# Moving the adaptive-modulation matvecs of layer 1 from the feed-forward halves into the mixing block, and onto VectorE alone

A Trainium2 kernel in Tile, reviewed for correctness before it was run.

## The reference

~~~python
import jax
import jax.numpy as jnp
from jax import lax
import numpy as np
D_MODEL = 1024
BATCH = 1
SEQ = 256
DEPTH = 2
GRID_W = 64
CTX_LEN = 256
M_HEADS = 4
M_HEAD_DIM = 256
M_WIDTH = M_HEADS * M_HEAD_DIM
M_CHUNK = 64
M_CONV = 3
A_HEADS = 8
A_NOPE = 128
A_ROPE = 64
A_VDIM = 128
A_QRANK = 384
A_KVRANK = 256
A_QBLOCK = 128
AXIS_ROT = A_ROPE // 2
ROPE_THETA = 10000.0
D_FF = 2816
N_BRANCH = 2
N_MOD = 9
EPS = 1e-6
IN_GROUPS = (('m_q', M_WIDTH), ('m_k', M_WIDTH), ('m_v', M_WIDTH), ('m_o', M_WIDTH), ('m_gate', 4 * M_HEADS), ('a_cq', A_QRANK), ('a_ckv', A_KVRANK), ('a_kr', A_ROPE), ('br_gate', N_BRANCH * D_MODEL))
IN_WIDTH = 4 * M_WIDTH + 4 * M_HEADS + A_QRANK + A_KVRANK + A_ROPE + N_BRANCH * D_MODEL
ALL_GROUPS = ('m_q', 'm_k', 'm_v', 'm_o', 'm_gate', 'a_cq', 'a_ckv', 'a_kr', 'br_gate')
CTX_KV_GROUPS = ('m_k', 'm_v', 'm_gate', 'a_ckv', 'a_kr')
kernel_name = 'hybrid_mlstm_mla_macaron_dit'
def _rmsnorm(x, g):
    xf = x.astype(jnp.float32)
    y = xf * lax.rsqrt(jnp.mean(xf * xf, axis=-1, keepdims=True) + EPS)
    return (y * g.astype(jnp.float32)).astype(x.dtype)
def _modulate(h, shift, scale):
    return h * (1 + scale) + shift
def _swiglu(h, w_up, w_dn):
    a, b = jnp.split(h @ w_up, 2, axis=-1)
    return (jax.nn.silu(a) * b) @ w_dn
def _short_conv(x, w):
    pad = M_CONV // 2
    T = x.shape[1]
    xp = jnp.pad(x, ((0, 0), (pad, pad), (0, 0)))
    return sum(xp[:, i:i + T] * w[i] for i in range(M_CONV))
def _project(h, w_in, names):
    sizes = dict(IN_GROUPS)
    offs, o = {}, 0
    for name, n in IN_GROUPS:
        offs[name] = o
        o += n
    w = w_in if names == ALL_GROUPS else jnp.concatenate([w_in[:, offs[k]:offs[k] + sizes[k]] for k in names], axis=1)
    z = h @ w
    cuts = np.cumsum([sizes[k] for k in names])[:-1].tolist()
    return dict(zip(names, jnp.split(z, cuts, axis=-1)))
def _rope_tables(row, col):
    inv = ROPE_THETA ** (-jnp.arange(0, AXIS_ROT, 2, dtype=jnp.float32) / AXIS_ROT)
    ang = jnp.concatenate([row[:, None] * inv, col[:, None] * inv], axis=-1)
    return jnp.cos(ang), jnp.sin(ang)
def _rope(x, cos, sin):
    xr = x.astype(jnp.float32).reshape(*x.shape[:-1], A_ROPE // 2, 2)
    x1, x2 = xr[..., 0], xr[..., 1]
    c, s = cos[:, None, :], sin[:, None, :]
    out = jnp.stack([x1 * c - x2 * s, x1 * s + x2 * c], axis=-1)
    return out.reshape(x.shape).astype(x.dtype)
def _mlstm_kvg(z, p):
    B, T = z['m_k'].shape[:2]
    k = jax.nn.silu(_short_conv(z['m_k'], p['w_conv'][:, M_WIDTH:])).reshape(B, T, M_HEADS, M_HEAD_DIM)
    v = z['m_v'].reshape(B, T, M_HEADS, M_HEAD_DIM)
    g = (z['m_gate'] + p['b_gate']).reshape(B, T, 2, 2, M_HEADS)
    return k, v, g
def _mlstm_q(z, p):
    B, T = z['m_q'].shape[:2]
    q = jax.nn.silu(_short_conv(z['m_q'], p['w_conv'][:, :M_WIDTH])) * (M_HEAD_DIM ** -0.5)
    return q.reshape(B, T, M_HEADS, M_HEAD_DIM)
def _mlstm_scan(k, v, ig, fg, state, q=None):
    B, T, H, dh = k.shape
    nc = T // M_CHUNK
    def chunks(a):
        a = a.astype(jnp.float32).reshape(B, nc, M_CHUNK, H, *a.shape[3:])
        return jnp.moveaxis(a, (1, 3), (0, 2))
    xs = (chunks(k), chunks(v), chunks(ig), chunks(jax.nn.log_sigmoid(fg.astype(jnp.float32))))
    if q is not None:
        xs = xs + (chunks(q),)
    tri = jnp.tril(jnp.ones((M_CHUNK, M_CHUNK), dtype=bool))
    def body(carry, xc):
        C, n, m = carry
        kc, vc, ic, lc = xc[:4]
        b = jnp.cumsum(lc, axis=-1)
        bL = b[..., -1]
        end_log = bL[..., None] - b + ic
        m_new = jnp.maximum(bL + m, jnp.max(end_log, axis=-1))
        a_state = jnp.exp(bL + m - m_new)
        w_end = jnp.exp(end_log - m_new[..., None])
        C_new = a_state[..., None, None] * C + jnp.einsum('bhs,bhsk,bhsv->bhkv', w_end, kc, vc)
        n_new = a_state[..., None] * n + jnp.einsum('bhs,bhsk->bhk', w_end, kc)
        new = (C_new, n_new, m_new)
        if q is None:
            return new, None
        qc = xc[4]
        dlog = jnp.where(tri, b[..., :, None] - b[..., None, :] + ic[..., None, :], -jnp.inf)
        inter = b + m[..., None]
        mj = jnp.maximum(inter, jnp.max(dlog, axis=-1))
        s = jnp.einsum('bhjd,bhsd->bhjs', qc, kc) * jnp.exp(dlog - mj[..., None])
        e_inter = jnp.exp(inter - mj)
        num = s @ vc + e_inter[..., None] * (qc @ C)
        den = jnp.sum(s, axis=-1) + e_inter * jnp.einsum('bhjk,bhk->bhj', qc, n)
        h = num / jnp.maximum(jnp.abs(den), jnp.exp(-mj))[..., None]
        return new, h
    state, hs = lax.scan(body, state, xs)
    if q is None:
        return state, None
    return state, jnp.moveaxis(hs, (0, 2), (1, 3)).reshape(B, T, H, dh)
def _identity(a):
    return a
def _flip(a):
    return a[:, ::-1]
def _mlstm_out(h, z, p):
    B, T = h.shape[:2]
    hn = _rmsnorm(h, p['g_mh'].reshape(M_HEADS, M_HEAD_DIM)).astype(z['m_o'].dtype).reshape(B, T, M_WIDTH)
    return jax.nn.sigmoid(z['m_o']) * hn
def _mla_kv(z, p, cos, sin):
    B, T = z['a_ckv'].shape[:2]
    kv = (_rmsnorm(z['a_ckv'], p['g_kva']) @ p['w_ukv']).reshape(B, T, A_HEADS, A_NOPE + A_VDIM)
    k_nope, v = kv[..., :A_NOPE], kv[..., A_NOPE:]
    k_rope = z['a_kr'][:, :, None, :]
    if cos is not None:
        k_rope = _rope(k_rope, cos, sin)
    k = jnp.concatenate([k_nope, jnp.broadcast_to(k_rope, (B, T, A_HEADS, A_ROPE))], axis=-1)
    return k, v
def _mla_q(z, p, cos, sin):
    B, T = z['a_cq'].shape[:2]
    q = (_rmsnorm(z['a_cq'], p['g_qa']) @ p['w_uq']).reshape(B, T, A_HEADS, A_NOPE + A_ROPE)
    q_nope, q_rope = q[..., :A_NOPE], q[..., A_NOPE:]
    if cos is not None:
        q_rope = _rope(q_rope, cos, sin)
    return jnp.concatenate([q_nope, q_rope], axis=-1)
def _attend(q, k, v):
    B, T, H, dqk = q.shape
    blk = min(A_QBLOCK, T)
    nb = T // blk
    scale = dqk ** -0.5
    qb = jnp.moveaxis(q.reshape(B, nb, blk, H, dqk), 1, 0)
    def one(qi):
        s = jnp.einsum('bqhd,bkhd->bhqk', qi, k).astype(jnp.float32) * scale
        pr = jax.nn.softmax(s, axis=-1).astype(v.dtype)
        return jnp.einsum('bhqk,bkhd->bqhd', pr, v)
    o = lax.map(one, qb)
    return jnp.moveaxis(o, 0, 1).reshape(B, T, H * v.shape[-1])
def _merge(hm, ha, z, p):
    g_m, g_a = jnp.split(jax.nn.sigmoid(z['br_gate']), N_BRANCH, axis=-1)
    return (g_m * (hm @ p['w_bm']) + g_a * (ha @ p['w_ba'])) @ p['w_out']
def _token_mix(hc, hx, p, cos, sin, ctx_out):
    zc = _project(hc, p['w_in'], ALL_GROUPS if ctx_out else CTX_KV_GROUPS)
    zx = _project(hx, p['w_in'], ALL_GROUPS)
    B = hx.shape[0]
    kc, vc, gc = _mlstm_kvg(zc, p)
    kx, vx, gx = _mlstm_kvg(zx, p)
    qc = _mlstm_q(zc, p) if ctx_out else None
    qx = _mlstm_q(zx, p)
    state0 = (jnp.zeros((B, M_HEADS, M_HEAD_DIM, M_HEAD_DIM), jnp.float32), jnp.zeros((B, M_HEADS, M_HEAD_DIM), jnp.float32), jnp.zeros((B, M_HEADS), jnp.float32))
    h_ctx, h_lat = 0.0, 0.0
    for d in range(2):
        f = _identity if d == 0 else _flip
        st_c, hcd = _mlstm_scan(f(kc), f(vc), f(gc[:, :, d, 0]), f(gc[:, :, d, 1]), state0, None if qc is None else f(qc))
        _, hxd = _mlstm_scan(f(kx), f(vx), f(gx[:, :, d, 0]), f(gx[:, :, d, 1]), st_c, f(qx))
        h_lat = h_lat + f(hxd)
        if ctx_out:
            h_ctx = h_ctx + f(hcd)
    k_c, v_c = _mla_kv(zc, p, None, None)
    k_x, v_x = _mla_kv(zx, p, cos, sin)
    a_lat = _attend(_mla_q(zx, p, cos, sin), jnp.concatenate([k_c, k_x], axis=1), jnp.concatenate([v_c, v_x], axis=1))
    y_lat = _merge(_mlstm_out(h_lat, zx, p), a_lat, zx, p)
    if not ctx_out:
        return None, y_lat
    a_ctx = _attend(_mla_q(zc, p, None, None), k_c, v_c)
    y_ctx = _merge(_mlstm_out(h_ctx, zc, p), a_ctx, zc, p)
    return y_ctx, y_lat
def setup_inputs(seed: int = 0) -> dict:
    key = jax.random.key(seed)
    ks = jax.random.split(key, 32)
    L, D = DEPTH, D_MODEL
    def nrm(k, shape, s):
        return s * jax.random.normal(k, shape, jnp.float32)
    def gain(k, shape):
        return 1.0 + 0.05 * jax.random.normal(k, shape, jnp.float32)
    ib = nrm(ks[20], (L, 2, M_HEADS), 0.1)
    fb = 3.0 + 3.0 * jax.random.uniform(ks[21], (L, 2, M_HEADS), jnp.float32)
    b_gate = jnp.stack([ib, fb], axis=2).reshape(L, 4 * M_HEADS)
    return {
        'x': nrm(ks[0], (BATCH, SEQ, D), 1.0),
        'c': nrm(ks[1], (BATCH, D), 1.0),
        'ctx': nrm(ks[2], (BATCH, CTX_LEN, D), 1.0),
        'c_ctx': nrm(ks[3], (D,), 1.0),
        'w_ada': nrm(ks[4], (L, D, N_MOD * D), 0.5 * D ** -0.5),
        'b_ada': nrm(ks[5], (L, N_MOD * D), 0.02),
        'g_n1': gain(ks[6], (L, D)),
        'g_n2': gain(ks[7], (L, D)),
        'g_n3': gain(ks[8], (L, D)),
        'w_ff1_up': nrm(ks[9], (L, D, 2 * D_FF), D ** -0.5),
        'w_ff1_dn': nrm(ks[10], (L, D_FF, D), D_FF ** -0.5),
        'w_ff2_up': nrm(ks[11], (L, D, 2 * D_FF), D ** -0.5),
        'w_ff2_dn': nrm(ks[12], (L, D_FF, D), D_FF ** -0.5),
        'w_in': nrm(ks[13], (L, D, IN_WIDTH), D ** -0.5),
        'b_gate': b_gate,
        'w_conv': nrm(ks[14], (L, M_CONV, 2 * M_WIDTH), M_CONV ** -0.5),
        'g_mh': gain(ks[15], (L, M_WIDTH)),
        'g_qa': gain(ks[16], (L, A_QRANK)),
        'g_kva': gain(ks[17], (L, A_KVRANK)),
        'w_uq': nrm(ks[18], (L, A_QRANK, A_HEADS * (A_NOPE + A_ROPE)), A_QRANK ** -0.5),
        'w_ukv': nrm(ks[19], (L, A_KVRANK, A_HEADS * (A_NOPE + A_VDIM)), A_KVRANK ** -0.5),
        'w_bm': nrm(ks[22], (L, M_WIDTH, D), M_WIDTH ** -0.5),
        'w_ba': nrm(ks[23], (L, A_HEADS * A_VDIM, D), (A_HEADS * A_VDIM) ** -0.5),
        'w_out': nrm(ks[24], (L, D, D), D ** -0.5),
        'g_final': gain(ks[25], (D,)),
    }
def reference(x, c, ctx, c_ctx, w_ada, b_ada, g_n1, g_n2, g_n3, w_ff1_up, w_ff1_dn, w_ff2_up, w_ff2_dn, w_in, b_gate, w_conv, g_mh, g_qa, g_kva, w_uq, w_ukv, w_bm, w_ba, w_out, g_final):
    S = x.shape[1]
    ROWS = S // GRID_W
    row = jnp.repeat(jnp.arange(ROWS, dtype=jnp.float32), GRID_W)
    col = jnp.tile(jnp.arange(GRID_W, dtype=jnp.float32), ROWS)
    cos, sin = _rope_tables(row, col)
    for l in range(DEPTH):
        last = l == DEPTH - 1
        p = {'w_in': w_in[l], 'b_gate': b_gate[l], 'w_conv': w_conv[l], 'g_mh': g_mh[l], 'g_qa': g_qa[l], 'g_kva': g_kva[l], 'w_uq': w_uq[l], 'w_ukv': w_ukv[l], 'w_bm': w_bm[l], 'w_ba': w_ba[l], 'w_out': w_out[l]}
        mx = [m[:, None, :] for m in jnp.split(jax.nn.silu(c) @ w_ada[l] + b_ada[l], N_MOD, axis=-1)]
        mc = jnp.split(jax.nn.silu(c_ctx) @ w_ada[l] + b_ada[l], N_MOD, axis=-1)
        x = x + 0.5 * mx[2] * _swiglu(_modulate(_rmsnorm(x, g_n1[l]), mx[0], mx[1]), w_ff1_up[l], w_ff1_dn[l])
        ctx = ctx + 0.5 * mc[2] * _swiglu(_modulate(_rmsnorm(ctx, g_n1[l]), mc[0], mc[1]), w_ff1_up[l], w_ff1_dn[l])
        y_ctx, y_lat = _token_mix(_modulate(_rmsnorm(ctx, g_n2[l]), mc[3], mc[4]), _modulate(_rmsnorm(x, g_n2[l]), mx[3], mx[4]), p, cos, sin, not last)
        x = x + mx[5] * y_lat
        x = x + 0.5 * mx[8] * _swiglu(_modulate(_rmsnorm(x, g_n3[l]), mx[6], mx[7]), w_ff2_up[l], w_ff2_dn[l])
        if not last:
            ctx = ctx + mc[5] * y_ctx
            ctx = ctx + 0.5 * mc[8] * _swiglu(_modulate(_rmsnorm(ctx, g_n3[l]), mc[6], mc[7]), w_ff2_up[l], w_ff2_dn[l])
    return _rmsnorm(x, g_final)
_drawn_inputs = setup_inputs
def setup_inputs(seed=0):
    import zlib
    import numpy as np
    out = dict(_drawn_inputs(seed))
    spreads = {}
    factors = {'g_n1': 5.148,
     'g_n2': 8.0,
     'g_n3': 5.458,
     'g_mh': 8.0,
     'g_qa': 8.0,
     'g_kva': 8.0,
     'w_uq': 2.687}
    for name, (base, spread) in spreads.items():
        noise = np.random.default_rng([zlib.crc32(name.encode()), seed]).standard_normal(out[name].shape)
        drawn = base * np.exp(spread * noise) if base else spread * noise
        out[name] = jnp.asarray(drawn.astype(out[name].dtype))
    for name, factor in factors.items():
        out[name] = (out[name] * factor).astype(out[name].dtype)
    return out
~~~

## The kernel before

This version passed the check below.

Parts that the change does not touch are left out, as marked.

~~~python
from itertools import chain, groupby
from contextlib import ExitStack, nullcontext
import numpy as np
import concourse.bass as bass
from concourse import mybir
F32 = mybir.dt.float32
F32R = mybir.dt.float32r
I32 = mybir.dt.int32
AF = mybir.ActivationFunctionType
ALU = mybir.AluOpType
AX = mybir.AxisListType
PSUM = bass.MemoryType.PSUM
P = 128
D = 1024
KB = D // P
T = 512
HALF = 256
DEPTH = 2
NH = 4
HD = 256
AH = 8
NOPE = 128
ROPE = 64
QR = 384
KVR = 256
DFF = 2816
FB = DFF // P
CH = FB // 2
NMOD = 9
EPS = 1e-6
GRID_W = 64
THETA = 10000.0
UW = 1024
CTX = slice(0, HALF)
LAT = slice(HALF, T)
MAGIC = 3072.0
RSQRT_BITS = float(0x5F3759DF)
AHEAD = 150
AHEAD_S = 110
SEVEN = ((0, 1), (1, 0))
FIRST = 4
STEPS = (FB - FIRST) // 2
CHUNKS = ((4, 1), (0, 4), (0, 4))
WB = 4
STB = 6
FEED = ((2, 10.5), (5, 10))
SLOW = (3, 2)
EARLY = 2
SOON = 40
TAIL = 2
START = ((4, 4), (4, 4))
MARKS = (7, 7, 7, 7, 7, 7)
BEHIND = {5: 2, 7: 10}
PLAIN = (0, 0, 0, 1, 1, 1, 1, 0)
ROOM = (((1, 2, 2), (2, 4, 4), (3, 4, 4), (4, 4, 6), (4, 4, 8)), ((2, 4, 4), (2, 4, 8), (3, 4, 8), (4, 4, 8), (4, 4, 8)))
GATES = [32 * d + 64 * k + h for d in range(2) for k in range(2) for h in range(4)]
SEL = [0, 1, 2, 3, 32, 33, 34, 35]
def _columns():
    cols, n = {}, 0
    def add(key, width):
        nonlocal n
        cols[key] = n
        n += width
    add("g_final", 8)
    add("cond", 16)
    for l in range(DEPTH):
        for name in ("g_n1", "g_n2", "g_n3", "g_mh"):
            add((name, l), 8)
        add(("b_ada", l), 72)
        add(("w_conv", l), 48)
        add(("g_qa", l), 3)
# ... lines 72 to 74 left out
COLS, NCOL = _columns()
# ... lines 76 to 125 left out
UNITS, NUNIT = _unit_index()
ADA = {g: 8 * i for i, g in enumerate([(0, g) for g in range(2, NMOD)] + [(1, g) for g in range(NMOD)])}
DN_SPLIT = ((0, 6), (6, CH))
def body(ctx, tc, A):
# ... lines 130 to 133 left out
    cp = ctx.enter_context(tc.tile_pool(name="const", bufs=1))
    wp = ctx.enter_context(tc.tile_pool(name="wp", bufs=3))
    ap_ = ctx.enter_context(tc.tile_pool(name="ap", bufs=54))
    sp = ctx.enter_context(tc.tile_pool(name="sp", bufs=4))
    pp = ctx.enter_context(tc.tile_pool(name="pp", bufs=8, space=PSUM))
    V, S, G, TE = nc.vector, nc.scalar, nc.gpsimd, nc.tensor
    def act(dt=F32, name="a"):
        return ap_.tile([P, 516], dt, tag="act", name=name)
    def psum(name="ps"):
        return pp.tile([P, 512], F32, tag="ps", name=name)
    hh = cp.tile([P, KB, T], F32R, name="hh")
    hl = cp.tile([P, KB, T], F32R, name="hl")
    vecs = cp.tile([P, NCOL], F32, name="vecs")
    consts = cp.tile([P, 2 * P + 2 * HALF], F32, name="consts")
# ... lines 148 to 151 left out
    dp = ctx.enter_context(tc.tile_pool(name="dram", bufs=1, space=bass.MemoryType.DRAM))
    aside = dp.tile([P, KB, T], F32, name="aside")
# ... lines 154 to 163 left out
    ones = cp.tile([P, P], F32, name="ones")
# ... lines 165 to 167 left out
    epsc = cp.tile([P, 1], F32, name="epsc")
    G.memset(epsc, EPS)
    sel_s = cp.tile([100, 8], F32, name="sel_s")
    sel = cp.tile([100, 8], F32R, name="sel")
    spread = cp.tile([P, P], F32, name="spread")
    zo = cp.tile([P, 2, 4], F32, name="zo")
    G.memset(zo, 0.0)
    G.memset(zo[:, :, 0:1], 1.0)
    gmh = cp.tile([P, DEPTH, KB], F32, name="gmh")
# ... lines 177 to 182 left out
    def pair(n):
# ... lines 184 to 186 left out
        return act(F32R, "hi")[:, :n], act(F32R, "lo")[:, :n]
    def split(src, n, hi_lo=None, scale=None):
        hi, lo = pair(n) if hi_lo is None else hi_lo
        if scale is None:
            S.activation(hi, src, AF.Copy)
            V.tensor_tensor(lo, src, hi.bitcast(F32), ALU.subtract)
        else:
            S.activation(hi, src, AF.Copy, scale=scale)
            V.scalar_tensor_tensor(lo, src, scale, hi.bitcast(F32), ALU.mult, ALU.subtract)
        return hi, lo
    ahead = [1]
    behind = []
    gates = []
    def load(dst, src):
        with tc.issue_after(behind.pop(0)) if behind else nullcontext():
            nc.sync.dma_start(dst, src)
    def unit(key, n, kb):
        with tc.high_priority(offset=ahead[0]):
            st = wp.tile([P, UW], F32, tag="st", name="st", bufs=STB)
            load(st[:, :n], wall[UNITS[key], :, :n])
            hi = wp.tile([P, UW], F32R, tag="wh", name="wh", bufs=WB)
            lo = wp.tile([P, UW], F32R, tag="wl", name="wl", bufs=WB)
            a, v = gates.pop(0) if gates else (None, None)
            with tc.issue_after(a) if a else nullcontext():
                S.activation(hi[:, :n], st[:, :n], AF.Copy)
            with tc.issue_after(v) if v else nullcontext():
                V.tensor_tensor(lo[:, :n], st[:, :n], hi[:, :n].bitcast(F32), ALU.subtract)
# ... lines 214 to 229 left out
    def mmu(parts, keys, n, kb, rhs, flip=False, turns=True):
        k0, nk = 0, len(rhs)
        for key in keys:
# ... lines 233 to 236 left out
            for _, group in groupby(order, lambda t: t[0] if turns else 0):
                for k, i in group:
# ... lines 239 to 243 left out
                    else:
                        a, al = a[:, sl], al[:, sl]
                    first, final_ = fresh and k0 + k == 0, end and k0 + k == nk - 1
                    TE.matmul(ps, a, b, start=first, stop=False)
                    TE.matmul(ps, a, bl, start=False, stop=False)
                    TE.matmul(ps, al, b, start=False, stop=final_)
                yield
            k0 += kb
    def run(gen):
        for _ in gen:
            pass
# ... lines 255 to 263 left out
    def tanh_half(out, src):
        held[0] = "tanh"
        S.activation(out, src, AF.Tanh, scale=0.5)
    def silu2(out, src):
        tanh_half(out, src)
        V.scalar_tensor_tensor(out, out, 1.0, src, ALU.add, ALU.mult)
    mods = {}
    mhalf = cp.tile([P, 2, 72], F32, name="mhalf")
    for l in range(DEPTH):
        for s in range(2):
            mods[l, s] = cp.tile([P, 72], F32, name=f"mod{l}{s}")
    def silu_rows():
        res = {}
        for s in range(2):
            for q in range(2):
                v = act(F32, "cb")[:, :512]
                load(v, cc.partition_broadcast(P)[:, s, q * 512 : (q + 1) * 512])
                res[s, q] = act(F32, "cs")[:, :512]
                silu2(res[s, q], v)
        return res
    def ada_first():
        scp = cp.tile([P, KB, 4], F32R, name="scp")
        sc3 = sc.rearrange("p (k s) -> p k s", s=2)
        split(sc3, 16, (scp[:, :, 0:2], scp[:, :, 2:4]))
        bias = cp.tile([P, 16], F32, name="bias")
# ... lines 289 to 311 left out
                    TE.transpose(pt[:, c : c + 4], row[0:4, j * P : (j + 1) * P], ident[0:4, 0:4])
            p4 = pt[:, 0:64].rearrange("p (t s) -> p t s", s=4)
            for s in (1, 0):
                m = mods[0, s]
                V.tensor_tensor(m[:, 0:16], p4[:, :, s], bias, ALU.add)
                V.tensor_tensor(m[:, 0:16], p4[:, :, 2 + s], m[:, 0:16], ALU.add)
                V.tensor_tensor(m[:, 8:16], m[:, 8:16], vecs[:, gn : gn + 8], ALU.mult)
    def ada_load(l, g, j):
        sts = []
        for q in range(2):
            st = act(F32, "ada")[:, :512]
            (nc.sync if l else nc.gpsimd).dma_start(st, ada[ADA[l, g] + j, :, q * 512 : (q + 1) * 512])
            sts.append(st)
        return sts
    def ada_block(cb, l, g, j, sts):
        t = g * 8 + j
        streams = (0, 1) if l < DEPTH - 1 or g < 5 else (1,)
        for q, st in enumerate(sts):
            for s in streams:
                o = st if s == streams[-1] else act(F32, "junk")[:, :512]
                dst = mhalf[:, s, t : t + 1] if q else mods[l, s][:, t : t + 1]
                if l and s != streams[-1]:
                    G.tensor_tensor(o, st, cb[s, q], ALU.mult)
                    S.activation(o, o, AF.Copy, scale=0.5, accum_out=dst)
                else:
                    V.scalar_tensor_tensor(o, st, 0.5, cb[s, q], ALU.mult, ALU.mult, accum_out=dst)
    def ada_group_end(l, g):
        streams = (0, 1) if l < DEPTH - 1 or g < 5 else (1,)
        c = COLS["b_ada", l] + g * 8
        for s in streams:
            m = mods[l, s][:, g * 8 : g * 8 + 8]
            V.tensor_tensor(m, m, mhalf[:, s, g * 8 : g * 8 + 8], ALU.add)
            V.tensor_tensor(m, m, vecs[:, c : c + 8], ALU.add)
            if g % 3 == 1:
                gn = COLS[("g_n1", "g_n2", "g_n3")[g // 3], l]
                V.scalar_tensor_tensor(m, m, 1.0, vecs[:, gn : gn + 8], ALU.add, ALU.mult)
            elif g in (2, 8):
                V.tensor_scalar(m, m, 0.5, None, ALU.mult)
    class Ada:
        def __init__(self, l, groups, ahead):
            self.todo = [(l, g, j) for g in groups for j in range(8)]
            self.n, self.done, self.loaded, self.ahead = len(self.todo), 0, [], ahead
            self.cb = None
        def load(self, upto):
            while len(self.loaded) < min(upto, self.n):
                self.loaded.append(ada_load(*self.todo[len(self.loaded)]))
        def run(self, frac):
            if self.cb is None:
                self.cb = silu_rows()
            while self.done < min(self.n, round(frac * self.n)):
                self.load(self.done + self.ahead)
                l, g, j = self.todo[self.done]
                ada_block(self.cb, l, g, j, self.loaded[self.done])
                if j == 7:
                    ada_group_end(l, g)
                self.done += 1
            self.load(self.done + self.ahead)
    def mod(l, s, g, j):
        return mods[l, s][:, g * 8 + j : g * 8 + j + 1]
    def newton(r, ss, n, width, t=None):
        t = act(F32, "nw")[:, :n] if t is None else t
        V.scalar_tensor_tensor(t, ss, width * EPS, r, ALU.add, ALU.mult)
        V.scalar_tensor_tensor(t, t, -0.5 / width, r, ALU.mult, ALU.mult)
        V.scalar_tensor_tensor(r, t, 1.5, r, ALU.add, ALU.mult)
    def rstd_of(sq_sum, n, width):
        ps = psum("nps")
        parts = sq_sum if isinstance(sq_sum, list) else [sq_sum]
        for i, t in enumerate(parts):
            TE.matmul(ps[:, :n], ones, t, start=i == 0, stop=i + 1 == len(parts))
        r = act(F32, "rstd")[:, :n]
        ln(r, ps[:, :n], bias=epsc, scale=1.0 / width)
        S.activation(r, r, AF.Exp, scale=-0.5)
        newton(r, ps[:, :n], n, width)
        return r
# ... lines 386 to 417 left out
    def mm_streams(ps, lhs, rhs, ks, start, stop):
        todo = [(k, a, b, s) for k in ks for a, b in ((0, 0), (1, 0), (0, 1)) for s in (0, 1)]
        for i, (k, a, b, s) in enumerate(todo):
            TE.matmul(
                ps[:, s * HALF : (s + 1) * HALF], lhs[k][a], rhs[k][s][b],
                start=start and i == 0, stop=stop and i + 1 == len(todo), skip_group_check=True,
            )
    def last_blocks(make, rhs, streams, l, g, norms, norm, tail=2):
        n = T if len(streams) == 2 else HALF
        c0 = 0 if len(streams) == 2 else HALF
        whole = KB if norms is None else KB - tail
        if norms is not None:
# ... lines 430 to 437 left out
        for nb in range(whole):
# ... lines 439 to 445 left out
            else:
                lhs = make(nb)
                ps = psum("dn")
                mm3(ps[:, :n], lhs, rhs)
            for s in streams:
                residual(ps, slice(s * HALF - c0, (s + 1) * HALF - c0), nb, l, s, g)
                if norms is not None:
                    norms[s].add(nb)
        lhs = [make(nb) for nb in range(whole, KB)]
        for s in reversed(streams):
            for i, nb in enumerate(range(whole, KB)):
                ps = psum("dn")
                if split_rhs:
                    mm3(ps[:, :HALF], lhs[i], [r[s] for r in rhs])
                else:
                    mm3(ps[:, :HALF], lhs[i], rhs, rsl=slice(s * HALF - c0, (s + 1) * HALF - c0))
                if s == 0 and i == 0:
                    norm(1)
                residual(ps, slice(0, HALF), nb, l, s, g)
                norms[s].add(nb)
        if norms is not None:
            s = streams[0]
            if s == 0:
                pending.append(lambda: norm(0))
            else:
                norm(1)
    def up(part, hp, up_keys, lhs, dst):
        w = part.stop - part.start
        pa, pb = psum("pa"), psum("pb")
# ... lines 475 to 478 left out
        else:
            run(mmu([(pa[:, :w], slice(0, P), True), (pb[:, :w], slice(P, 2 * P), True)], up_keys, UW, 4, hp, turns=False))
        t = act(F32, "sg")[:, :w]
        silu2(t, pa[:, :w])
        V.scalar_tensor_tensor(t, t, 0.5, pb[:, :w], ALU.mult, ALU.mult)
        gh, gl = dst
        S.activation(gh, t, AF.Copy)
        V.tensor_tensor(gl, t, gh.bitcast(F32), ALU.subtract)
    def ff(l, f, streams, queue, after):
        g0 = 0 if f == 0 else 6
        cols = slice(0, T) if len(streams) == 2 else LAT
        n = T if len(streams) == 2 else HALF
        step = [0.0]
        def drip(w):
            step[0] += w
            if queue:
                queue.run(step[0] / (2 * CH + 0.7 * (2 * KB - 3)))
        def at(dst, part):
            return [d[:, part.start - cols.start : part.stop - cols.start] for d in dst]
        for c in range(2):
            blocks = range(c * CH, (c + 1) * CH)
# ... lines 500 to 502 left out
            if c == 0:
                for i in blocks[:2]:
                    early.append((i, units(keys[i], UW, 4)))
                    if ahead[0] > 1:
                        ahead[0] = EARLY
                for part in (LAT, CTX) if len(streams) == 2 else (LAT,):
                    for i, lhs in early:
                        up(part, hpairs(part), None, lhs, at(gs[i], part))
# ... lines 511 to 548 left out
    def differences():
        L, C = hx.pop(1), hx.pop(0)
# ... lines 551 to 572 left out
    class Step:
        def __init__(self, l, f, t):
            self.l, self.f, self.t = l, f, t
            self.st, self.v, self.ps = {}, {}, {}
            self.dst = [None, None]
        def src(self, q):
            return wall[UNITS["up7", self.l, self.f, self.t, q]]
        def fresh(self, n, q):
            self.st[n] = wp.tile([P, UW], F32, tag="st", name="st", bufs=STB)
# ... lines 582 to 586 left out
        def weights(self, r):
            with tc.high_priority(offset=AHEAD_S):
# ... lines 589 to 603 left out
                hi = wp.tile([P, UW], F32R, tag="wh", name="wh", bufs=WB)
                lo = wp.tile([P, UW], F32R, tag="wl", name="wl", bufs=WB)
# ... lines 606 to 608 left out
        def product(self, r, mark):
# ... lines 610 to 616 left out
            for i, (k, p, x, y) in enumerate(todo):
                with tc.issue_after(mark) if mark and i == 0 else nullcontext():
                    mm = TE.matmul(
                        ps[:, p * HALF : (p + 1) * HALF], w[x][:, p, k], hx["op", r][k][y],
                        start=new and i == 0, stop=i + 1 == len(todo), skip_group_check=True,
                    )
            self.after(r)
            return mm.ins
        def tile(self, name):
            return act(F32, name)[:, :T]
        def out(self, s, t, b):
            V.scalar_tensor_tensor(t, t, -0.5, b, ALU.mult, ALU.mult)
            hi, lo = (act(F32R, n)[:, :T] for n in ("gh", "gl"))
            parts7(t, hi, lo)
            self.dst[s] = [(hi[:, i * HALF : (i + 1) * HALF], lo[:, i * HALF : (i + 1) * HALF]) for i in range(2)]
        def after(self, r):
            v, ps = self.v, self.ps
            if r in (1, 6, 7):
                with tc.high_priority(offset=SOON):
                    v[r] = self.tile("s" + "abc"[(1, 6, 7).index(r)])
                    S.activation(v[r], ps[1], AF.Copy)
            if r == 2:
                v[2] = self.tile("a7")
                with tc.high_priority(offset=SOON):
                    V.tensor_tensor(v[2], ps[2], v[1], ALU.add)
            if r in (2, 6) and 2 in v and 6 in v:
                with tc.high_priority(offset=SOON):
                    V.tensor_tensor(ps[2], ps[3], v[6], ALU.add)
            if r == 2:
                v["lat"] = self.tile("t7")
                silu2(v["lat"], v[2])
            elif r == 7:
                v["b"] = self.tile("b7")
                V.tensor_tensor(v["b"], ps[3], v[7], ALU.add)
            elif r == 3:
                v["ctx"] = self.tile("t7")
                silu2(v["ctx"], ps[2])
                self.out(0, v["ctx"], v["b"])
            elif r == 4:
                self.out(1, v["lat"], ps[1])
    def ff7(l, f, queue, after):
        g0 = 0 if f == 0 else 6
        done = [0.0]
        def drip(w):
            done[0] += w
            if queue:
                queue.run(min(1.0, done[0] / (STEPS + len(CHUNKS) * KB * 2 / 7 - 2)))
        steps = [Step(l, f, t) for t in range(STEPS)]
        t0, mark = 0, None
        for c, (first, n) in enumerate(CHUNKS):
            gs = []
            if first:
                keys = [[("up", l, f, i, u) for u in range(2)] for i in range(first)]
                early = [(i, units(keys[i], UW, 4)) for i in range(2)]
                for s, part in ((1, LAT), (0, CTX)):
                    for i, lhs in early:
# ... lines 673 to 676 left out
                        gs[i][s] = hi, lo
                        if s == 0 and i == 1:
                            rest = differences()
                            next(rest)
                for i in range(2, first):
                    gs.append(pair(T))
                    up(slice(0, T), hpairs(slice(0, T)), keys[i], None, gs[i])
                next(rest, None)
                gs[2:] = [{s: [x[:, (CTX, LAT)[s]] for x in g] for s in (0, 1)} for g in gs[2:]]
            mine = steps[t0 : t0 + n]
            t0 += n
            for st in mine:
                t = st.t
                order = [(t, 1), (t, 2), (t, 6), (t + 1, 5), (t, 7), (t, 3), (t, 4)]
                if t == 0:
                    order.insert(0, (t, 5))
                if t == STEPS - 2:
                    order.insert(6, (t + 1, 1))
                if t == STEPS - 1:
                    order = [(t, 6), (t, 2), (t, 7), (t, 3), (t, 4)]
                for u, r in order:
                    mark = steps[u].product(r, mark)
                    drip(1 / 7)
                gs += [{s: st.dst[s][i] for s in (0, 1)} for i in range(2)]
            def make(nb, c=c, nk=len(gs)):
                r = units([("dn7", l, f, c, nb)], nk * P, nk)
                drip(2 / 7)
                return r
            norms = {s: Norm((CTX, LAT)[s]) for s in (0, 1)} if c + 1 == len(CHUNKS) else None
            last_blocks(make, gs, [0, 1], l, g0 + 2, norms, lambda s: after(norms[s], s), 3)
        if queue:
            queue.run(1.0)
    def mix(l, after):
        last = l == DEPTH - 1
        allc = slice(0, T)
        qc = LAT if last else allc
        qn = qc.stop - qc.start
        q0 = qc.start
        hall, hq = hpairs(allc), hpairs(qc)
        two = (slice(0, P), slice(P, 2 * P))
        qstr = (1,) if last else (0, 1)
        ready = {}
        if not last:
            put_aside()
        class Feed:
            def __init__(self):
                self.items, self.chains, self.slow, self.done = [], [], [], set()
                self.pumps = 0
            def add(self, key, gen):
                self.items.append((key, gen))
            def chain(self, key, gen):
                self.chains.append((key, gen))
            def draw(self, chains, n):
                while n and chains:
                    key, gen = chains[0]
                    try:
                        next(gen)
                        n -= 1
                    except StopIteration:
                        chains.pop(0)
                        self.done.add(key)
            def pump(self, n=1):
                self.draw(self.chains, n)
                for _ in range(n):
                    self.pumps += 1
                    if self.pumps % SLOW[last] == 0:
                        self.draw(self.slow, 1)
            def advance(self, i):
                key, gen = self.items[i]
                try:
                    next(gen)
                    return True
                except StopIteration as e:
                    self.items.pop(i)
                    if e.value is None:
                        self.done.add(key)
                    else:
                        self.chain(key, e.value)
                    return False
            def step(self, n=1, open_=lambda key: True):
                while n:
                    i = next((i for i, (key, _) in enumerate(self.items) if open_(key)), None)
                    if i is None:
                        return
                    n -= self.advance(i)
            def until(self, key):
                while key not in self.done:
                    i = next((i for i, (k, _) in enumerate(self.items) if k == key), None)
                    if i is not None:
                        self.advance(i)
                    elif self.chains:
                        self.draw(self.chains, 1)
                    else:
                        self.draw(self.slow, 1)
        feed = Feed()
        pump = feed.pump
        def banks():
            if qn == T:
# ... lines 775 to 780 left out
        def pairs2(his, los):
            return list(zip(halves(his), halves(los)))
        def split_gen(jobs, scale=None):
            for src, hi, _ in jobs:
                S.activation(hi, src, AF.Copy, scale=1.0 if scale is None else scale)
                yield
            for src, hi, lo in jobs:
                if scale is None:
                    V.tensor_tensor(lo, src, hi.bitcast(F32), ALU.subtract)
                else:
                    V.scalar_tensor_tensor(lo, src, scale, hi.bitcast(F32), ALU.mult, ALU.subtract)
                yield
        def conv_start(ps):
            cpd = act(F32, "cpd")[:, : 2 * 258].rearrange("p (s t) -> p s t", s=2)
            G.memset(cpd[:, :, 0:1], 0.0)
            G.memset(cpd[:, :, 257:258], 0.0)
            S.activation(cpd[:, :, 1:257], ps.rearrange("p (s t) -> p s t", s=2), AF.Copy)
            return cpd
        def conv_gen(jobs, scale):
            mid = []
            for cpd, wc, _, _ in jobs:
# ... lines 802 to 818 left out
            for c_, s_ in zip(mid, sg):
                V.scalar_tensor_tensor(s_, s_, 1.0, c_, ALU.add, ALU.mult)
                yield
            yield from split_gen([(s_, hi, lo) for s_, (_, _, hi, lo) in zip(sg, jobs)], 0.5 * scale)
        def gate_rows():
            ps = psum("gps")
# ... lines 825 to 828 left out
            V.tensor_scalar(i_[0:36, :T], ps[0:36, :], bg[0:36], None, ALU.add)
            feed.slow.append(("gate rows", gate_chain(f, i_, e)))
        def gate_chain(f, i_, e):
            rows = lambda t, a=0, b=36: t[a:b, :T]
# ... lines 833 to 845 left out
            G.memset(rows(bl), 0.0)
            def scan(dst, src0, src1, d, cols, init, op0, op1):
                a = 32 * d
                o, p, q = dst[a : a + 4, cols], src0[a : a + 4, cols], src1[a : a + 4, cols]
                if d:
                    o, p, q = o[:, ::-1], p[:, ::-1], q[:, ::-1]
# ... lines 852 to 866 left out
            edge = sp.tile([36, 3], F32, tag="edge", name="edge")
# ... lines 868 to 899 left out
        def gate_cols():
            feed.until("gate rows")
            nm, pk1, pk2, pk3 = ready["gate"]
            colA = sp.tile([P, 4, 4, 4], F32, tag="colA", name="colA", bufs=1)
            colE = sp.tile([P, 2, 4, 4], F32, tag="colE", name="colE", bufs=1)
            colM = sp.tile([P, 4, 2, 4], F32, tag="colM", name="colM", bufs=1)
# ... lines 906 to 945 left out
        def rope_gen(z, c0, then):
# ... lines 947 to 957 left out
            yield from then
        def head_parts(z, dst):
            own = slice(0, 64), slice(64, 128)
            for a, t in zip(own, dst):
# ... lines 962 to 966 left out
        def head_qkv(h):
# ... lines 968 to 970 left out
            K = [(act(F32R, "kh")[:, :T], act(F32R, "kl")[:, :T]) for _ in range(2)]
# ... lines 972 to 979 left out
            Q = pairs2(his, los)
# ... lines 981 to 1016 left out
        class Head:
            def __init__(self, h):
                self.h, self.pm, self.e, self.pp = h, {}, {}, {}
                self.ht = [act(F32, "ht") for _ in qstr]
                self.ssq = sp.tile([P, 4], F32, tag="ssq", name="ssq")
                self.rr = sp.tile([P, 8], F32, tag="rr", name="rr")
# ... lines 1023 to 1055 left out
            def scores(self, s, sbs):
                Q, K, _ = ready["qkv", self.h]
# ... lines 1058 to 1109 left out
            def scale(self):
                js = slice(q0 // P, 4)
                rs = sp.tile([P, 4], F32, tag="rs", name="rs")
                nw = sp.tile([P, 4], F32, tag="nw", name="nw")
                half_bits = sp.tile([P, 4], I32, tag="hb", name="hb")
# ... lines 1115 to 1172 left out
        def mla_proj(p):
# ... lines 1174 to 1176 left out
            his, los = [act(F32R, "qnh") for _ in ps], [act(F32R, "qnl") for _ in ps]
            run(split_gen([(a, b[:, :T], c[:, :T]) for a, b, c in zip(ps, his, los)]))
            ps = psum("uqr")
            yield from mmu([(ps[:, :qn], two[0], True)], [("uqr", l, p)], 3 * P, 3, cq)
            pump(2)
            z = act(F32, "qz")
            S.activation(z[:, :qn], ps[:, :qn], AF.Copy)
            lhs = units([("ukv", l, p)], UW, 2)
            kn = []
# ... lines 1186 to 1190 left out
            pump(2)
            run(split_gen(kn))
            yield
            qr = pair(qn)
            rope = rope_gen(z, HALF - q0, head_parts(z[:, :qn], qr))
            next(rope)
            mv = []
            for t in range(2):
# ... lines 1199 to 1203 left out
                yield
            run(rope)
            run(split_gen(mv))
            yield
            ready["mla", p] = pairs2(his, los), qr, [k[1:] for k in kn], [v[1:] for v in mv]
        scale = (NOPE + ROPE) ** -0.5
        def mla():
            def scores(p, hd, s):
                feed.until(("mla", p))
                qn_, qr, kn, _ = ready["mla", p]
                nk = T if s else HALF
# ... lines 1215 to 1223 left out
                for qb in range(2):
                    mx.append(sp.tile([P, 3], F32, tag="mx", name="mx", bufs=8))
                    V.reduce_max(mx[qb][:, 0:1], ps[qb], AX.X, negate=True)
                    V.tensor_scalar(mx[qb][:, 0:1], mx[qb][:, 0:1], scale, None, ALU.mult)
                    pump()
                for qb in range(2):
                    pr.append(act(F32, "pr")[:, :nk])
                    S.activation(pr[qb], ps[qb], AF.Exp, bias=mx[qb][:, 0:1], scale=scale, accum_out=mx[qb][:, 1:2])
                    pump()
                for qb in range(2):
                    V.reciprocal(mx[qb][:, 2:3], mx[qb][:, 1:2])
                    S.activation(pr[qb], pr[qb], AF.Copy, scale=mx[qb][:, 2:3])
                    pump()
                return pr
# ... lines 1238 to 1252 left out
            def values(p, hd, s, pt):
# ... lines 1254 to 1262 left out
                if has[2 * p] is None:
                    has[2 * p : 2 * p + 2] = halves([act(F32, "ha") for _ in range(qn // HALF)])
                S.activation(has[2 * p + hd][:, s * HALF - q0 : (s + 1) * HALF - q0], ps[:, :HALF], AF.Copy)
            todo = [(p, hd, s) for p in range(AH // 2) for hd in range(2) for s in reversed(qstr)]
            probs = []
# ... lines 1268 to 1283 left out
        for cols in (LAT, CTX):
            h_ = hpairs(cols)
            if cols == LAT or not last:
                for b in range(3):
                    mm3(pq[b][:, cols.start - q0 : cols.stop - q0], lhs[b // 2], h_, lsl=two[b % 2], late=True)
# ... lines 1289 to 1292 left out
        z = act(F32, "krz")[:, :T]
        S.activation(z[0:64], pk[0:64], AF.Copy)
        S.activation(z[64:128], pk[0:64], AF.Copy)
        gz = act(F32, "gz")[:, :T]
        S.activation(gz[64:80], pk[64:80], AF.Copy)
        ps = [psum("ckv"), psum("ckv")]
        run(mmu([(ps[b], two[b], True) for b in range(2)], [("ckv", l, 0), ("ckv", l, 1)], UW, 4, hall))
        kr = act(F32R, "krh")[:, :T], [act(F32R, "krl")[:, :T] for _ in range(2)]
        own = slice(0, 64), slice(64, 128)
        def key_parts():
            S.activation(kr[0], z, AF.Copy)
            yield
            for hd in range(2):
# ... lines 1306 to 1309 left out
        rope = rope_gen(z, HALF, key_parts())
        next(rope)
        cq = lowrank(*sq, qn, QR, "g_qa")
        sq = lowrank_squares(ps, T)
        feed.add(("qkv", 0), head_qkv(0))
        feed.step(START[last][0])
        run(rope)
        ckv = lowrank(*sq, T, KVR, "g_kva")
        feed.step(START[last][1])
        gate_rows()
        for p in range(AH // 2):
            feed.add(("mla", p), mla_proj(p))
        feed.add("gate", gate_cols())
        for h in range(NH):
            if h + 1 < NH:
                feed.add(("qkv", h + 1), head_qkv(h + 1))
            feed.add(("o", h), head_o(h))
            feed.add(("br", h), branch(h))
        for nb in range(NH, KB):
            feed.add(("br", nb), branch(nb))
        def room_for(head):
            q, o, b = ROOM[last][head + 1]
            top = {"qkv": q, "o": o, "br": b}
            return lambda key: key[0] not in top or key[1] < top[key[0]]
        due = 0.0
        for h, rate in chain(((-1, FEED[last][0]) for _ in mla()), ((h, FEED[last][1]) for h in mlstm())):
            due += rate
            feed.step(int(due), room_for(h))
            due -= int(due)
        ys = []
        has = [split(t, qn) for t in has]
        hms = [split(t, qn, scale=gmh[:, l, i : i + 1]) for i, t in enumerate(hms)]
        for nb in range(KB):
            feed.until(("br", nb))
            gt = ready.pop(("br", nb))
            for src, key, g in ((has, "ba", gt[1]), (hms, "bm", gt[0])):
                ps = psum(key)
                run(mmu([(ps[:, :qn], slice(0, P), True)], [(key, l, nb)], UW, 8, src))
                V.scalar_tensor_tensor(g, g, 1.0, ps[:, :qn], ALU.add, ALU.mult)
            V.tensor_tensor(gt[0], gt[0], gt[1], ALU.add)
            ys.append(split(gt[0], qn, scale=0.5))
        if not last:
            bring_back()
        streams = [1] if last else [0, 1]
        norms = {s: Norm((CTX, LAT)[s]) for s in streams}
        last_blocks(
            lambda nb: units([("out", l, nb)], UW, 8),
            ys, streams, l, 5, norms, lambda s: after(norms[s], s), 1 if last else TAIL,
        )
    c0 = COLS["cond"]
    sc = cp.tile([P, 16], F32, name="sc")
# ... lines 1361 to 1369 left out
    norm_apply(Norm(CTX), 0, 0, 0, r0[:, CTX])
    def final(nm, s):
        r = nm.rstd()
        for j in range(KB):
            t = act(F32, "fo")[:, :HALF]
            V.scalar_tensor_tensor(t, xs[j][:, LAT], vcol("g_final", j), r, ALU.mult, ALU.mult)
            nc.sync.dma_start(out[:, j, :], t)
    nc.sync.dma_start(spread, spread_d)
    nc.sync.dma_start(sel_s, sel_d)
    V.tensor_copy(sel, sel_s)
    def normed(l, f, g):
        do = seven if (l, f) in SEVEN else norm_apply
        return lambda nm, s: do(nm, l, s, g)
    def half(l, f, queue, after):
        if (l, f) in SEVEN:
            ff7(l, f, queue, after)
        else:
            ff(l, f, [1] if l == DEPTH - 1 and f else [0, 1], queue, after)
    for l in range(DEPTH):
        last = l == DEPTH - 1
        half(l, 0, Ada(0, range(2, 9), 2) if l == 0 else Ada(l, range(5, 9), 2), normed(l, None, 3))
        mix(l, normed(l, 1, 6))
        half(l, 1, None if last else Ada(l + 1, range(5), 2), final if last else normed(l + 1, 0, 0))
def _pack(I):
    f = np.float32
    col = lambda v: v.reshape(-1, P).T
    xT = np.concatenate([I["ctx"][0], I["x"][0]], 0).T.reshape(KB, P, T).transpose(1, 0, 2)
    cc = np.stack([I["c_ctx"], I["c"][0]])
    wa = np.stack([I["w_ada"][l].T.reshape(NMOD, 8, P, D) for l in range(DEPTH)])
    ada = np.concatenate([wa[l, g] for l, g in ADA])
    ada0 = I["w_ada"][0][:, : 2 * D].reshape(KB, P, 2 * D)
    vecs = np.zeros((P, NCOL), f)
    def put(key, v):
        vecs[:, COLS[key] : COLS[key] + v.shape[1]] = v
    put("g_final", col(I["g_final"]))
    put("cond", np.stack([col(cc[0]), col(cc[1])], 2).reshape(P, 16))
    wall = np.zeros((NUNIT, P, UW), f)
    def unit(key, a):
        a = a.reshape(P, -1)
        wall[UNITS[key], :, : a.shape[1]] = a
    def rows2(key, w):
        a = w.reshape(KB, P, -1).transpose(1, 0, 2)
        for u in range(2):
            unit(key + (u,), np.ascontiguousarray(a[:, 4 * u : 4 * u + 4]))
# ... lines 1414 to 1467 left out
    t = np.arange(HALF)
    half = ROPE // 4
    inv = THETA ** (-np.arange(0, ROPE // 2, 2, dtype=f) / f(ROPE // 2))
    ang = np.concatenate([(t // GRID_W).astype(f)[:, None] * inv, (t % GRID_W).astype(f)[:, None] * inv], 1)
# ... lines 1472 to 1476 left out
    consts = np.concatenate([eye, swap, np.tile(cos, (2, 1)), np.tile(sin, (2, 1))], 1)
# ... lines 1478 to 1484 left out
def kernel(**inputs):
# ... lines 1486 to 1490 left out
    aps = {
        k: nc.dram_tensor(k, a.shape, mybir.dt.from_np(a.dtype), kind="ExternalInput").ap()
        for k, a in arrays.items()
    }
    aps["out"] = nc.dram_tensor("out", (P, KB, HALF), F32, kind="ExternalOutput").ap()
# ... lines 1496 to 1501 left out
~~~

## The change

Apart from layer 0's groups 0 and 1, the modulation vectors of each layer come from 1024-wide row products that run in the background of larger phases. The change spreads layer 1's share differently: fewer groups run behind layer 0's second feed-forward, and the mixing block of layer 1 gets a queue of its own. `Feed.pump` advances that queue by one block on every sixth pump while the mLSTM heads run. The GpSimd plus ScalarE variant of a block is dropped, so every product is one fused VectorE instruction with an accumulator output.

~~~diff
--- before.py
+++ after.py
@@ -46,8 +46,9 @@
 FEED = ((2, 10.5), (5, 10))
 SLOW = (3, 2)
 EARLY = 2
 SOON = 40
+EVERY = 6
 TAIL = 2
 START = ((4, 4), (4, 4))
 MARKS = (7, 7, 7, 7, 7, 7)
 BEHIND = {5: 2, 7: 10}
@@ -329,13 +330,9 @@
         for q, st in enumerate(sts):
             for s in streams:
                 o = st if s == streams[-1] else act(F32, "junk")[:, :512]
                 dst = mhalf[:, s, t : t + 1] if q else mods[l, s][:, t : t + 1]
-                if l and s != streams[-1]:
-                    G.tensor_tensor(o, st, cb[s, q], ALU.mult)
-                    S.activation(o, o, AF.Copy, scale=0.5, accum_out=dst)
-                else:
-                    V.scalar_tensor_tensor(o, st, 0.5, cb[s, q], ALU.mult, ALU.mult, accum_out=dst)
+                V.scalar_tensor_tensor(o, st, 0.5, cb[s, q], ALU.mult, ALU.mult, accum_out=dst)
     def ada_group_end(l, g):
         streams = (0, 1) if l < DEPTH - 1 or g < 5 else (1,)
         c = COLS["b_ada", l] + g * 8
         for s in streams:
@@ -354,8 +351,11 @@
             self.cb = None
         def load(self, upto):
             while len(self.loaded) < min(upto, self.n):
                 self.loaded.append(ada_load(*self.todo[len(self.loaded)]))
+        def next(self):
+            if self.done < self.n:
+                self.run((self.done + 1) / self.n)
         def run(self, frac):
             if self.cb is None:
                 self.cb = silu_rows()
             while self.done < min(self.n, round(frac * self.n)):
@@ -705,9 +705,9 @@
             norms = {s: Norm((CTX, LAT)[s]) for s in (0, 1)} if c + 1 == len(CHUNKS) else None
             last_blocks(make, gs, [0, 1], l, g0 + 2, norms, lambda s: after(norms[s], s), 3)
         if queue:
             queue.run(1.0)
-    def mix(l, after):
+    def mix(l, queue, after):
         last = l == DEPTH - 1
         allc = slice(0, T)
         qc = LAT if last else allc
         qn = qc.stop - qc.start
@@ -720,9 +720,9 @@
             put_aside()
         class Feed:
             def __init__(self):
                 self.items, self.chains, self.slow, self.done = [], [], [], set()
-                self.pumps = 0
+                self.pumps, self.queue = 0, None
             def add(self, key, gen):
                 self.items.append((key, gen))
             def chain(self, key, gen):
                 self.chains.append((key, gen))
@@ -738,8 +738,10 @@
             def pump(self, n=1):
                 self.draw(self.chains, n)
                 for _ in range(n):
                     self.pumps += 1
+                    if self.queue and self.pumps % EVERY == 0:
+                        self.queue.next()
                     if self.pumps % SLOW[last] == 0:
                         self.draw(self.slow, 1)
             def advance(self, i):
                 key, gen = self.items[i]
@@ -1333,10 +1335,13 @@
             return lambda key: key[0] not in top or key[1] < top[key[0]]
         due = 0.0
         for h, rate in chain(((-1, FEED[last][0]) for _ in mla()), ((h, FEED[last][1]) for h in mlstm())):
             due += rate
+            feed.queue = queue if h >= 0 else None
             feed.step(int(due), room_for(h))
             due -= int(due)
+        if queue:
+            queue.run(1.0)
         ys = []
         has = [split(t, qn) for t in has]
         hms = [split(t, qn, scale=gmh[:, l, i : i + 1]) for i, t in enumerate(hms)]
         for nb in range(KB):
@@ -1387,10 +1392,10 @@
             ff(l, f, [1] if l == DEPTH - 1 and f else [0, 1], queue, after)
     for l in range(DEPTH):
         last = l == DEPTH - 1
         half(l, 0, Ada(0, range(2, 9), 2) if l == 0 else Ada(l, range(5, 9), 2), normed(l, None, 3))
-        mix(l, normed(l, 1, 6))
-        half(l, 1, None if last else Ada(l + 1, range(5), 2), final if last else normed(l + 1, 0, 0))
+        mix(l, Ada(l, range(5, 9), 2) if last else None, normed(l, 1, 6))
+        half(l, 1, None if last else Ada(l + 1, range(3), 2), final if last else normed(l + 1, 0, 0))
 def _pack(I):
     f = np.float32
     col = lambda v: v.reshape(-1, P).T
     xT = np.concatenate([I["ctx"][0], I["x"][0]], 0).T.reshape(KB, P, T).transpose(1, 0, 2)
~~~

## The check

The check is the build for the chip, then a run in the instruction-level simulator with its race detector on. The run must end, and the outputs must be finite and agree with the reference within bounds. The ways it can end:

A. it passes
B. a data race: two accesses to the same memory (SBUF, PSUM or DRAM) that nothing orders, a PSUM bank conflict among them
C. a semaphore race: a wait that different increments can meet, or an increment or clear that is not ordered with a wait and can change what the wait sees
D. deadlock or hang: instructions wait on each other for ever, whether the build finds the cycle, the simulator stops, or the run times out
E. NaN or inf turns up in an output or on the way
F. wrong values: finite, but they differ from the reference by more than the check allows
G. a read of memory that was never written or still holds another tile's data, or an access out of bounds
H. the build refuses the kernel: no space, an operand or instruction that the hardware rules do not allow, or a check of the builder such as low-precision accumulation
I. the chip stops the program with an error

## The review, before the run

**Coverage of the modulation groups (least trusted).** Each layer needs groups 0 to 8, eight columns each, in `mods[l, s]`. These are plain `cp.tile([P, 72], F32, ...)` tiles, and no memset is visible.

Layer 0 is unchanged. `ada_first` writes columns 0 to 15, which are groups 0 and 1. `Ada(0, range(2, 9), 2)` supplies the rest.

Layer 1 before the change:
- `Ada(l + 1, range(5), 2)` in `half(0, 1)` gave groups 0 to 4.
- `Ada(l, range(5, 9), 2)` in `half(1, 0)` gave groups 5 to 8.
- Together these are all nine groups.

Layer 1 after the change:
- `half(0, 1)` has `Ada(l + 1, range(3), 2)`, which gives groups 0, 1 and 2.
- `half(1, 0)` is a context line and still says `else Ada(l, range(5, 9), 2)`, which gives groups 5 to 8.
- `mix(1)` gets `Ada(l, range(5, 9), 2) if last`, which gives groups 5 to 8 a second time.
- Groups 3 and 4, columns 24 to 39, have no visible writer for either stream. `half(1, 0)` would need `range(3, 5)`.

The reader comes soon. `half(1, 0, ..., normed(l, None, 3))` goes to `ff7`, because (1, 0) is in `SEVEN`. Its final `last_blocks` calls `after(norms[s], s)`. `(1, None)` is not in `SEVEN`, so this is `norm_apply(nm, 1, s, 3)`. That function's body is left out, but g=3 is the shift group and g=4 the scale group. In `ada_group_end`, `g % 3 == 1` folds `g_n2` into group 4.

So the norm takes `mods[1, s][:, 24:40]` as per-partition scalars. The tile has a name of its own in the const pool, which is opened first and stays open, so no older tile's data lies there. The bytes are unwritten, and the simulator holds NaN in them. The values feed `hh`/`hl`, every projection of `mix(1)`, and the output. Tile cannot add an ordering, because there is no write to order against. Tile's slot rule does not obviously stop it either, since other columns of the same tile were written earlier.

**Duplicate groups 5 to 8.** The second run rewrites each `dst` through `accum_out`, then `ada_group_end` repeats the add, bias and gain. Each column starts from a fresh accumulator result, so the values come out the same. Tile sees the rewrites as ordinary dependencies. Group 5 is read in the last `last_blocks` of `mix`, after `queue.run(1.0)`. This is wasteful but safe.

**`ada_block` on VectorE.** The factor 0.5 is kept. Stream 0 writes `junk`, and only the last stream overwrites `st` in place, so `st` is still whole when stream 0 reads it. Safe.

**Queue mechanics.** `next` calls `run((done + 1) / n)`, with n = 32, which rounds to one more block. `run(1.0)` finishes the remainder. `ada_block` never calls `pump`, so there is no recursion. `mix(0)` passes `None`, and both uses test for it. Safe.

**Slots.** During the mLSTM phase the queue adds two long-lived `cs` tiles, about four `ada` tiles and some transient tiles to the 54 `act` slots. Layer 1 has 256 query columns, so its query-side needs are smaller. However, `ROOM[1]` is more generous, and much of `mix` is left out. A slot deadlock at build is possible but not shown by the code.

**PSUM, semaphores, DMA.** The queue uses no PSUM. All ordering is generated by Tile. Loads for `l = 1` go through `nc.sync` into pool tiles as before. No new race is visible.

**Numerics.** Apart from the missing columns the arithmetic is equivalent, so finite wrong values are unlikely. The first fault is the read of unwritten columns. The same event could be reported as NaN on the way.

Chances: A 3, B 1, C 1, D 9, E 32, F 3, G 49, H 2, I 0.

Forecast: G

## The result

The version read memory that it had not written, or went out of bounds.

~~~text
RuntimeError: Attempt to read data for sbuf tensor mod11_112 (id: 29) accessed memory that's uninitialized
~~~

## The repair

A later version passed the same check. Against the failing version:

~~~diff
--- before.py
+++ after.py
@@ -1386,19 +1386,19 @@
         do = seven if (l, f) in SEVEN else norm_apply
         return lambda nm, s: do(nm, l, s, g)
     def half(l, f, queue, after):
         if (l, f) in SEVEN:
             ff7(l, f, queue, after)
         else:
             ff(l, f, [1] if l == DEPTH - 1 and f else [0, 1], queue, after)
     for l in range(DEPTH):
         last = l == DEPTH - 1
-        half(l, 0, Ada(0, range(2, 9), 2) if l == 0 else Ada(l, range(5, 9), 2), normed(l, None, 3))
+        half(l, 0, Ada(0, range(2, 9), 2) if l == 0 else Ada(l, range(3, 5), 2), normed(l, None, 3))
         mix(l, Ada(l, range(5, 9), 2) if last else None, normed(l, 1, 6))
         half(l, 1, None if last else Ada(l + 1, range(3), 2), final if last else normed(l + 1, 0, 0))
 def _pack(I):
     f = np.float32
     col = lambda v: v.reshape(-1, P).T
     xT = np.concatenate([I["ctx"][0], I["x"][0]], 0).T.reshape(KB, P, T).transpose(1, 0, 2)
     cc = np.stack([I["c_ctx"], I["c"][0]])
     wa = np.stack([I["w_ada"][l].T.reshape(NMOD, 8, P, D) for l in range(DEPTH)])
     ada = np.concatenate([wa[l, g] for l, g in ADA])
~~~

## Why

Layer 1 needs nine modulation groups of eight columns each for its latent stream, and `ada_block` gives its context stream the first five; they stand in `mods[l, s]`, a tile allocated by `mods[l, s] = cp.tile([P, 72], F32, name=f"mod{l}{s}")`. The tile starts out unwritten. Only the `Ada` queues fill layer 1's tiles in the code shown.

Before the change, two queues covered all nine groups:
- `Ada(l + 1, range(5), 2)` behind `half(0, 1)` gave groups 0 to 4.
- `Ada(l, range(5, 9), 2)` behind `half(1, 0)` gave groups 5 to 8.

The change narrowed the first to `Ada(l + 1, range(3), 2)` and gave groups 5 to 8 to `mix`. The call between them kept `else Ada(l, range(5, 9), 2)`. Layer 1 then had 0 to 2, 5 to 8, and 5 to 8 again. Groups 3 and 4, columns 24 to 39, were never written for either stream.

Those columns are read at the end of `half(1, 0)`. That call passes `normed(l, None, 3)`, and `(1, None)` is not in `SEVEN`, so the call goes to `norm_apply(nm, l, s, g)` with g = 3. Its body is left out. The scale is prepared in `ada_group_end` under `g % 3 == 1`, where group 4 takes `g_n2`, so groups 3 and 4 belong to this norm.

The message names `mod11_112`. The name `mod11` is l = 1, s = 1, the latent stream of layer 1. That fits `last_blocks`, which emits `norm(1)` inside the tail and only appends `norm(0)` to `pending`. No slot or semaphore is involved: there was no write for Tile to order the read after.

The repair changes one line, to `else Ada(l, range(3, 5), 2)`. Groups 0 to 2, 3 to 4 and 5 to 8 now each come once, and the double work is gone too. This is a cure, because the missing products are computed; no memset hides the hole.

The new blocks are also emitted in time, although `queue.run(1.0)` in `ff7` stands after the norm:
- `STEPS` is (22 − 4) / 2 = 9, so the divisor in `drip` is 9 + 24 · 2/7 − 2, about 13.86.
- The 63 products add 9 in sevenths, and each of the 24 `make` calls adds 2/7 (eight per chunk, as the divisor supposes; one branch of `last_blocks` is left out).
- The fraction reaches 1.0 at the 17th `make`, the first of the last chunk.
- The norms come after all 24, since `lhs = [make(nb) for nb in range(whole, KB)]` stands before them.

Everything else in the change stays in the version that passed: `EVERY`, `Ada.next`, the pump hook, `queue.run(1.0)` in `mix`, and the VectorE-only `ada_block`. None of it caused this failure.

The message gives neither the column nor the reading instruction. That the read was of columns 24 to 39 in `norm_apply` follows from the group count and from the one-line repair, not from tool text.

## On a chip

Yes, it would do harm: no code shown computes columns 24 to 39 of layer 1's modulation tiles, so a chip would use whatever bytes lay there as shift and scale in that norm, and nothing would make the output right. This rests on the code; what SBUF would hold there is not shown, and no chip run is shown.

## The review in hindsight

The forecast was right in letter and cause. The deciding step was the tally of groups per layer across all call sites, including the one the diff left alone: "Groups 3 and 4, columns 24 to 39, have no visible writer for either stream. `half(1, 0)` would need `range(3, 5)`." The repair is exactly that line.

It then followed the unwritten columns to their reader through `normed(l, None, 3)` and saw that nothing earlier could have left data in this tile. It gave E a large share, and the refusal of the read itself settled that in favour of G.

One statement stood without its support: "Each column starts from a fresh accumulator result". The earlier passing version supports it, since there `accum_out` wrote into columns that nothing had written before.

## What to carry to other kernels

When work on parts of one buffer is moved between phases, list the ranges of every call site, the unchanged ones included, and check that they cover the whole exactly once. A range that appears twice is a hint that another is missing. Then check that each part is emitted before its first reader. Earlier writes to other columns of the same tile do not make the unwritten columns readable, and automatic ordering cannot help where no write exists.
